# A change to a kernel

A Trainium2 kernel in raw Bass. Each change is traced through the code before it is run; then its result is given, and at the end why.

## The inputs

From the reference program:

~~~python
D_MODEL = 1024
BATCH = 1
SEQ = 1024
DEPTH = 2
N_MIXERS = 2
N_LRU_LAYERS = (DEPTH + N_MIXERS - 1) // N_MIXERS
N_RWKV_LAYERS = DEPTH // N_MIXERS
D_RNN = 1280
LRU_BLOCKS = 10
LRU_BLOCK = D_RNN // LRU_BLOCKS
CONV_WIDTH = 4
LRU_C = 8.0
LRU_MIN_RAD = 0.9
LRU_MAX_RAD = 0.999
RW_HEAD = 64
RW_HEADS = D_MODEL // RW_HEAD
LORA_DECAY = 64
LORA_AAA = 64
LORA_MV = 32
LORA_GATE = 160
N_SHIFT_MIX = 6
RW_GN_EPS = 64e-5
D_FF = ((8 * D_MODEL // 3 + 255) // 256) * 256
D_PLE = 256
RMS_EPS = 1e-6
_first_inputs = first_inputs
_narrow_inputs = first_inputs
DEPTH_2 = 1
D_MIX = D_MODEL
D_SSM = D_MIX // 2
D_ATTN = D_MIX // 2
SSM_GROUP_CH = 16
SSM_GROUPS = D_SSM // SSM_GROUP_CH
SSM_STATE = 64
HEAD_DIM = 64
N_HEADS = D_ATTN // HEAD_DIM
KV_HEADS = 2
Q_PER_KV = N_HEADS // KV_HEADS
WINDOW = 128
BLOCK = 128
EPS = 1e-6
SPLIT_SIZES = (D_SSM, D_SSM, N_HEADS * HEAD_DIM, KV_HEADS * HEAD_DIM, KV_HEADS * HEAD_DIM, D_ATTN)
D_IN = sum(SPLIT_SIZES)
def setup_inputs(seed=0):
    out = dict(first_inputs(seed))
    for name, value in second_inputs(seed + 1).items():
        if name != "x":
            out[name + "_2"] = value
    return out
def setup_inputs(seed=0):
    import zlib
    import numpy as np
    out = dict(_drawn_inputs(seed))
    spreads = {}
    factors = {'ssm_b_glu_2': 8.0, 'attn_sinks_2': 3.68, 'pl_b_gate_2': 8.0}
    for name, (base, spread) in spreads.items():
        noise = np.random.default_rng([zlib.crc32(name.encode()), seed]).standard_normal(out[name].shape)
        drawn = base * np.exp(spread * noise) if base else spread * noise
        out[name] = jnp.asarray(drawn.astype(out[name].dtype))
    for name, factor in factors.items():
        out[name] = (out[name] * factor).astype(out[name].dtype)
    return out
~~~

## The kernel

This version passes the check below. Parts that the changes do not touch are left out, as marked.

~~~python
from contextlib import ExitStack
import concourse.bass as bass
import numpy as np
from concourse import mybir
F32 = mybir.dt.float32
F32R = mybir.dt.float32r
BF16 = mybir.dt.bfloat16
ACT = mybir.ActivationFunctionType
ALU = mybir.AluOpType
AXX = mybir.AxisListType.X
P = 128
T = 1024
D = 1024
KD = D // P
HALF = 512
NT = T // P
# ... lines 17 to 21 left out
RMS_EPS = 1e-6
# ... lines 23 to 38 left out
STREAM = [("hawk_in", 20, 1024, 1280), ("hawk_out", 8, 1280, 1280)]
# ... lines 40 to 51 left out
        self.sem = ctx.enter_context(nc.semaphore(name))
        self.base = 0
class Chain:
    def __init__(self, ctx, nc, name):
        self.sem = ctx.enter_context(nc.semaphore(name))
        self.at = 0
    def link(self, eng, ins):
        ins.then_inc(self.sem, 1)
        self.at = self.at + 1
        eng.wait_ge(self.sem, self.at)
    def enter(self, i, per, first=0):
        self.base = self.at
        self.at = i * per + (self.base - first * per)
    def leave(self, per, times):
        self.at = self.base + per * times
class Shared:
    pass
def col(g, name, i=0):
    c = VCOL[name]
    return g.vec[:, bass.ds(c + i, 1)] if not isinstance(i, int) else g.vec[:, c + i:c + i + 1]
def load_blocks(sp, g, k, q):
    name, n, *width = STREAM[k]
    first = g.first_block[k]
# ... lines 75 to 79 left out
    first = g.first_block[k]
# ... lines 81 to 89 left out
def stream_phase(sp, pool, nc, g, k):
    pairs = STREAM[k][1] // 2
# ... lines 92 to 97 left out
def keep_busy(nc, g, b, n):
    rows = g.ident[:].bitcast(BF16).rearrange("p (o s) -> p o s", o=1).broadcast_to([P, 2, 2 * P])
    for _ in range(n):
        nc.tensor.matmul(g.ps[:, b, :], g.ident[:, 0:P // 2].bitcast(BF16), rows, start=True, stop=True)
def product(nc, g, s, units, xh, xl, acc, at=0, ready=None, start=True, stop=True):
    for kt in range(units):
# ... lines 104 to 111 left out
def paired(pe, nc, g, first, units, xh, xl, acc, tail=None, between=None, lead=0):
# ... lines 113 to 115 left out
    for kt in range(units):
# ... lines 117 to 125 left out
def alone(pe, nc, g, first, units, xh, xl, acc, lead=0, at=0, between=None, last_at=None):
# ... lines 127 to 134 left out
def banks(g, b):
    return g.ps[:, b:b + 2, :]
def flat(ap):
    return ap.rearrange("p a b -> p (a b)")
def norm_act(act, nc, g, src, tmp, summed=False, between=None):
    if not summed:
        for kt in range(KD):
            if kt >= 2:
                act.wait_ge(g.sq_used.sem, g.sq_used.base + kt - 1)
            act.wait_ge(g.src_loaded[kt].sem, 16)
            nc.scalar.activation(tmp.sq[:, kt % 2, :], src[:, kt, :], ACT.Square).then_inc(g.sq_ready.sem, 1)
    act.wait_ge(g.ms_ready.sem, g.ms_ready.base + 1)
    nc.scalar.activation(tmp.root[:], tmp.ms[:], ACT.Sqrt).then_inc(g.root_ready.sem, 1)
    if between is not None:
        between()
    act.wait_ge(g.bc_done.sem, g.bc_done.base + 1)
    nc.scalar.activation(tmp.rstd[:], flat(banks(g, 6)), ACT.Copy).then_inc(g.rstd_ready.sem, 1)
def norm_dve(dve, nc, g, tmp, summed=False):
    if not summed:
        for kt in range(KD):
            dve.wait_ge(g.sq_ready.sem, g.sq_ready.base + kt + 1)
            if kt == 0:
                ins = nc.vector.tensor_copy(g.sumsq[:], tmp.sq[:, 0, :])
            else:
                dve.wait_ge(g.sq_used.sem, g.sq_used.base + kt)
                ins = nc.vector.tensor_tensor(g.sumsq[:], g.sumsq[:], tmp.sq[:, kt % 2, :], ALU.add)
            ins.then_inc(g.sq_used.sem, 1)
    dve.wait_ge(g.ss_done.sem, g.ss_done.base + 1)
    nc.vector.tensor_scalar(tmp.ms[:], g.ps[:, 6, 0:NT], 1.0 / D, RMS_EPS, ALU.mult, ALU.add).then_inc(g.ms_ready.sem, 1)
    dve.wait_ge(g.root_ready.sem, g.root_ready.base + 1)
    g.chain_dve.link(dve, nc.vector.reciprocal(tmp.inv[:], tmp.root[:]))
    for j in range(NT):
        ins = nc.vector.tensor_scalar(tmp.diag[:, j, :], g.ident[:], tmp.inv[:, j:j + 1], None, ALU.mult)
    ins.then_inc(g.diag_ready.sem, 1)
def norm_pe(pe, nc, g, tmp):
    sums_pe(pe, nc, g)
    spread_pe(pe, nc, g, tmp)
# ... lines 172 to 174 left out
        ins = nc.tensor.matmul(g.ps[:, 6, j:j + 1], g.sumsq[:, j * P:(j + 1) * P], g.ones[:, 0:1], start=True, stop=True)
# ... lines 176 to 180 left out
    for hf in (0, 1):
        ins = nc.tensor.matmul(g.ps[:, 6 + hf, :], g.ones[:], flat(tmp.diag[:, 4 * hf:4 * hf + 4, :]), start=True, stop=True)
    ins.then_inc(g.bc_done.sem, 1)
def norm_advance(g):
    for s, n in ((g.sq_ready, KD), (g.sq_used, KD), (g.ms_ready, 1), (g.root_ready, 1), (g.ss_done, 1),
                 (g.diag_ready, 1), (g.bc_done, 1), (g.rstd_ready, 1)):
        s.base += n
def norm_temps(ctx, nc, g):
    t = Shared()
    t.sq = ctx.enter_context(nc.sbuf_tensor(g.name("sq"), [P, 2, T], F32))
    small = ctx.enter_context(nc.sbuf_tensor(g.name("norm_small"), [P, 3 * NT], F32))
    norm_views(t, g, small)
    return t
def norm_views(t, g, small):
    t.ms, t.root, t.inv = (small[:, n * NT:(n + 1) * NT] for n in range(3))
    t.rstd = t.sq[:, 0, :]
    t.diag = g.sumsq[:].rearrange("p (j q) -> p j q", j=NT)
    t.xn = (t.sq[:, 1, :], g.sumsq[:])
def normed_dve(dve, nc, g, gain, tmp, xh, xl, summed=False, between=None):
# ... lines 200 to 203 left out
    def lo(kt):
        dve.wait_ge(g.xhi_ready.sem, g.xhi_ready.base + kt + 1)
        nc.vector.tensor_tensor(xl[:, kt, :], tmp.xn[kt % 2], xh[:, kt, :].bitcast(F32), ALU.subtract).then_inc(g.x_split.sem, 1)
    for kt in range(KD):
# ... lines 208 to 213 left out
def normed_act(act, nc, g, tmp, xh, summed=False, between=None):
    norm_act(act, nc, g, g.h, tmp, summed, between)
    for kt in range(KD):
# ... lines 217 to 223 left out
def deferred_act(act, nc, g, gain, tmp, xh, between=None):
    for kt in range(KD):
# ... lines 226 to 234 left out
    for kt in range(KD):
# ... lines 236 to 256 left out
    for kt in range(KD):
# ... lines 258 to 260 left out
def last_blocks_dve(dve, nc, g, sq, rows, add, before=0):
    for kt in range(KD):
# ... lines 263 to 272 left out
        ins = nc.vector.tensor_scalar(tmp.diag[:, j, :], g.ident[:], tmp.inv[:, j:j + 1], None, ALU.mult)
# ... lines 274 to 277 left out
        for hf in (0, 1):
            last = nc.tensor.matmul(acc[:, hf, :], w[:, s, c:c + P], x[:, hf, :], start=start and n == 0, stop=stop and n == 2)
    return last
def carry_wait(nc, g):
    nc.scalar.activation(g.gap[:, 1:2], g.ones[:, 0:1], ACT.Copy)
def clear_sum(dve, nc, g):
    g.chain_dve.link(dve, nc.vector.memset(g.sumsq[:], 0.0))
def sum_square(dve, nc, g, q, s, sq, before=0):
    dve.wait_ge(g.sq_used.sem, q * 2 + (g.sq_used.base + before + s))
    dve.wait_ge(g.sq_ready.sem, q * 2 + (g.sq_ready.base + before + s + 1))
    nc.vector.tensor_tensor(g.sumsq[:], g.sumsq[:], sq[:, s, :], ALU.add).then_inc(g.sq_used.sem, 1)
def split_dve(dve, nc, g, src, xh, xl, n):
    for kt in range(n):
# ... lines 291 to 293 left out
    for kt in range(n):
# ... lines 295 to 297 left out
def split_pair(ctx, nc, g, n):
    hi = ctx.enter_context(nc.sbuf_tensor(g.name("xh"), [P, n, T], F32R))
    lo = ctx.enter_context(nc.sbuf_tensor(g.name("xl"), [P, n, T], F32R))
    return hi, lo
def dense_pe(pe, nc, g, k, units, xh, xl, lead, rest, together=False):
    first = g.first_block[k]
    pairs = STREAM[k][1] // 2
# ... lines 305 to 309 left out
        paired(pe, nc, g, first, units, xh, xl, (banks(g, 0), banks(g, 2)), lead=lead)
    else:
        alone(pe, nc, g, first, units, xh, xl, banks(g, 0), lead=lead).then_inc(g.block_done.sem, 1)
# ... lines 313 to 317 left out
def hawk(nc, g):
    with ExitStack() as ctx:
        prod = ctx.enter_context(nc.sbuf_tensor("lru_prod", [P, KR, T], F32))
# ... lines 321 to 326 left out
def rwkv(nc, g):
    with ExitStack() as ctx:
        nxt = ctx.enter_context(nc.sbuf_tensor("rw_next", [P, 10, T], F32))
        small = ctx.enter_context(nc.sbuf_tensor("rw_small", [P, KD + NC], F32))
# ... lines 331 to 336 left out
        ple(nc, g, block, m, 1, total=True)
# ... lines 338 to 343 left out
    m.stage = placed(nc, g, "ffn_stage", [P, 2, T], 120)
    m.eh, m.el = (placed(nc, g, n, [P, 3, HALF], 128 + 6 * k, F32R) for k, n in enumerate(("ffn_wh", "ffn_wl")))
    m.wsum = placed(nc, g, "ffn_wsum", [P, 2, HALF], 140)
    m.tmp = Shared()
    m.tmp.sq = placed(nc, g, "sq", [P, 2, T], 144)
    norm_views(m.tmp, g, placed(nc, g, "norm_small", [P, 3 * NT], 152))
    operands = lambda even, odd, sums: {B11: even[:, 0], T4_: even[:, 1], B21: odd[:, 0], B22: odd[:, 1], T2_: sums[:, 0], T3_: sums[:, 1], T1_: sums[:, 2]}
    m.hi, m.lo = operands(m.xh_even, m.xh_odd, m.xh_sums), operands(m.xl_even, m.xl_odd, m.xl_sums)
# ... lines 352 to 354 left out
    m.ffn_rows.hi, m.ffn_rows.lo = ([(even, odd)[kt % 2][:, :, kt // 2, :] for kt in range(KD)] for even, odd in ((m.xh_even, m.xh_odd), (m.xl_even, m.xl_odd)))
# ... lines 356 to 358 left out
    m.ple_rows.hi, m.ple_rows.lo = [m.tile_hi[i] for i in free], [m.tile_lo[i] for i in free]
    m.ph, m.pl = (placed(nc, g, n, [P, 2, T], 112 + 8 * k, F32R) for k, n in enumerate(("ple_ph", "ple_pl")))
    m.pt = placed(nc, g, "ple_pt", [P, 2, T], 128)
    m.ple_rstd = placed(nc, g, "ple_rstd", [P, T], 136)
    m.sg = placed(nc, g, "ple_sg", [P, 2, T], 64)
    m.gained = placed(nc, g, "ple_gained", [P, 2, T], 72)
    m.gt = placed(nc, g, "ple_gt", [P, T], 88)
    m.gained_sum = placed(nc, g, "ple_gained_sum", [P, T], 92)
    return m
def hawk_in(nc, g, prod):
    k = g.phase["hawk_in"]
    first = g.first_block[k]
    ch = g.chain_dve
    with ExitStack() as ctx:
        xh, xl = split_pair(ctx, nc, g, KD)
        sb = lambda name, shape, dt=F32: ctx.enter_context(nc.sbuf_tensor(g.name(name), shape, dt))
# ... lines 375 to 380 left out
        tmp = Shared()
        tmp.sq = buf[:, 0:2, :]
        small = sb("lru_small", [P, 3 * NT + 8 * KR])
        norm_views(tmp, g, small)
        rstd = prod[:, KR - 1, :]
# ... lines 386 to 515 left out
        for s_, n in ((g.lam_abs, 1), (g.lam_exp, 1), (g.sp_ready, 1), (g.hhi_ready, KR), (g.sg_ready, KR), (g.xhi_ready, KD),
                      (g.x_split, KD), (g.xc_ready, KR), (g.rch_ready, KR), (g.rc_split, KR), (g.r_ready, KR),
                      (g.gates_read, KR), (g.a_ready, KR), (g.q_ready, KR), (g.root2_ready, KR), (g.prod_ready, KR)):
# ... lines 519 to 521 left out
    first = g.first_block[k]
    xh, xl = (placed(nc, g, n, [P, KR, T], 64 + 40 * at, F32R) for at, n in enumerate(("hawk_xh", "hawk_xl")))
    m.ffn_rows.after = KR
# ... lines 525 to 550 left out
    first = g.first_block[k]
    att = placed(nc, g, "rw_att", [P, KD, T], 0)
    xh, xl = (placed(nc, g, n, [P, KD, T], 64 + 32 * at, F32R) for at, n in enumerate(("rw_o_xh", "rw_o_xl")))
    m.ffn_rows.after = KD
    @block.sync
    def _(sp):
        for kt in range(KD):
# ... lines 558 to 578 left out
def add_to_h(dve, nc, g, first, s, q, acc=0):
    dve.wait_ge(g.block_done.sem, q * 2 + (first + s + 1))
    ht = g.h[:, q * 2 + s, :] if isinstance(q, int) else flat(g.h[:, bass.ds(q * 2 + s, 1), :])
# ... lines 582 to 588 left out
def ffn(nc, g, block, mem, layer):
    k_in = g.phase[f"ffn_in{layer}"]
    first = g.first_block[k_in]
# ... lines 592 to 596 left out
    rows, nxt = mem.ffn_rows, mem.ple_rows
    eh, el, wsum, part, stage, tmp = mem.eh, mem.el, mem.wsum, mem.part, mem.stage, mem.tmp
    nxt.after = KD + 2
    rstd = [tmp.rstd[:, hf * HALF:(hf + 1) * HALF] for hf in (0, 1)]
    sg, hid = tmp.sq[:, 1, :], g.sumsq[:]
# ... lines 602 to 673 left out
    def _(pool):
        def add(out, a, b, op):
            nc.gpsimd.tensor_tensor(out, a, b, op).then_inc(g.weight_sum.sem, 1)
        def low(m, n):
            hi, lo = slot(n)
# ... lines 679 to 708 left out
    def _(pe):
        def combined(m, n, acc, ready=None):
            hi, lo = slot(n)
# ... lines 712 to 745 left out
        for kt in range(KD):
# ... lines 747 to 753 left out
        for kt in range(KD):
# ... lines 755 to 870 left out
    def _(dve):
        ch = g.chain_dve
        def gained(out, kt, part, less):
# ... lines 874 to 901 left out
        def gate(m, hf, factor):
            if hf == 0:
                dve.wait_ge(g.product_done.sem, prods(m, A12))
                dve.wait_ge(g.half_ready.sem, m * 2 + (g.half_ready.base - 1))
                nc.vector.tensor_tensor(gated[0], acc[A12], t1, ALU.add).then_inc(g.gate_sum.sem, 1)
            else:
                dve.wait_ge(g.product_done.sem, prods(m, S4_))
                dve.wait_ge(g.fourth_part.sem, m + g.fourth_part.base)
                nc.vector.tensor_tensor(gated[1], acc[S4_], u2, ALU.add).then_inc(g.gate_sum.sem, 1)
            dve.wait_ge(g.gate_sum.sem, m * 2 + (g.gate_sum.base + hf + 1))
            nc.vector.tensor_tensor(gated[hf], gated[hf], factor[hf], ALU.mult).then_inc(g.gate_part.sem, 1)
# ... lines 913 to 946 left out
        dve.wait_ge(g.rstd_ready.sem, g.rstd_ready.base + 1)
        dve.wait_ge(g.block_done.sem, first + 1)
        nc.vector.tensor_tensor(sg, flat(banks(g, 0)), tmp.rstd, ALU.mult).then_inc(g.gate_part.sem, 2)
# ... lines 950 to 955 left out
        nc.vector.tensor_tensor(sg, sg, tmp.rstd, ALU.mult).then_inc(g.gate_done.sem, 2)
        dve.wait_ge(g.gate_done.sem, g.gate_done.base + 2)
        dve.wait_ge(g.block_done.sem, first + 2)
        nc.vector.tensor_tensor(hid, flat(banks(g, 2)), sg, ALU.mult).then_inc(g.half_ready.sem, 2)
# ... lines 960 to 1003 left out
        with dve.Fori(1, KD // 2 - 1) as q:
# ... lines 1005 to 1013 left out
        for n in (0, 1):
            dve.wait_ge(g.xhi_ready.sem, g.xhi_ready.base + KD + n + 1)
            nc.vector.tensor_tensor(mem.pl[:, n, :], mem.pt[:, n, :], mem.ph[:, n, :].bitcast(F32), ALU.subtract).then_inc(g.x_split.sem, 1)
        with dve.Fori(0, KD // 2) as q:
# ... lines 1018 to 1021 left out
        last_blocks_dve(dve, nc, g, tmp.sq, nxt, lambda kt: add_to_h(dve, nc, g, first_out[2], kt % 2, kt // 2), KD)
    norm_advance(g)
    for s_, n in ((g.xhi_ready, KD), (g.x_split, KD), (g.row_scaled, KD // 2), (g.t_raw, KD), (g.t_high, 16), (g.t_low, 16),
# ... lines 1025 to 1029 left out
        s_.base += n
def ple(nc, g, block, mem, layer, total=False):
    k = g.phase[f"ple{layer}"]
    first = g.first_block[k]
    rows, tmp, ph, pl = mem.ple_rows, mem.tmp, mem.ph, mem.pl
    rstd, sg, gt, gained, gained_sum = mem.ple_rstd[:], mem.sg, mem.gt[:], mem.gained, mem.gained_sum
# ... lines 1036 to 1042 left out
    def _(pe):
        def gate(s, kt, acc):
            return unit(nc, g, s, kt, rows.hi[kt], rows.lo[kt], acc, kt == 0, kt == KD - 1)
        def embedding(s, acc):
            return product(nc, g, s, 2, ph, pl, acc, at=KD)
        pe.wait_ge(g.w_split.sem, first + 1)
        pe.wait_ge(g.acc_free.sem, first - 1)
        for kt in range(KD):
# ... lines 1051 to 1053 left out
            gate(0, kt, banks(g, 0))
        pe.wait_ge(g.acc_free.sem, first)
        embedding(0, banks(g, 2)).then_inc(g.block_done.sem, 1)
        spread_pe(pe, nc, g, tmp)
        pe.wait_ge(g.w_split.sem, first + 2)
        for kt in range(KD):
# ... lines 1060 to 1075 stand in the diff
            for n, src in enumerate((g.sumsq, gained_sum)):
                for j in range(NT):
                    last = nc.tensor.matmul(g.ps[:, 6, n * NT + j:n * NT + j + 1], src[:, j * P:(j + 1) * P], g.ones[:, 0:1], start=True, stop=True)
            last.then_inc(g.totals_done.sem, 1)
    @block.scalar
    def _(act):
        act.wait_ge(g.ms_ready.sem, g.ms_ready.base + 1)
# ... lines 1083 to 1098 stand in the diff
        diag_dve(dve, nc, g, tmp)
        dve.wait_ge(g.rstd_ready.sem, g.rstd_ready.base + 1)
# ... lines 1101 to 1131 stand in the diff
RW_W, RW_A, RW_G, RW_R, RW_K, RW_V = range(6)
DECAY = -float(np.exp(-0.5))
LEVELS = (2, 4, 8, 16)
# ... lines 1135 to 1154 left out
LORAS = [("rw_w", 1, ACT.Tanh, "w0", RW_W), ("rw_a", 1, ACT.Copy, "a0", RW_A), ("rw_g", 2, ACT.Sigmoid, None, RW_G)]
# ... lines 1156 to 1163 left out
def rw_mixes(nc, g, nxt, small):
    with ExitStack() as ctx:
        sb = lambda name, shape, dt=F32: ctx.enter_context(nc.sbuf_tensor(g.name(name), shape, dt))
        xn = nxt[:].rearrange("p n t -> p (n t)")[:, 10 * T - KD * (1 + T):].rearrange("p (k t) -> p k t", k=KD)
# ... lines 1168 to 1172 left out
        stage = sb("rw_stage", [P, 2, T])
# ... lines 1174 to 1176 left out
        reset, tiny, norm_eps = core_constants(g)
        by_chunk = lambda ap: ap.rearrange("p (c t) -> p c t", c=NC)
        halves = lambda ap: ap.rearrange("p (a b) -> p a b", a=2)
# ... lines 1180 to 1188 stand in the diff
        nth_hidden = lambda n: SPLIT_AT[NL] + AHEAD if n == NL else SPLIT_AT[n + 1] - 1
        low_count = lambda i, kt: g.x_split.base + nth(i, kt) + 1
        hidden_low_count = lambda n: g.x_split.base + nth_hidden(n) + 1
        stored = lambda i, q: 64 * i + 16 * q
        with nc.Block(no_gpsimd_drain=True) as block:
            @block.sync
            def _(sp):
                def load(name, q, s):
                    k = g.phase[name]
                    sp.wait_ge(g.w_split.sem, g.first_block[k] + 2 * q + s - 1)
                    sp.dma_start(g.wraw[:, s, 0:STREAM[k][2 + s]], g.wdram[name][s][q]).then_inc(g.w_loaded[s].sem, 16)
                def store(i, ms):
                    for m in ms:
                        sp.wait_ge(g.lora_read.sem, g.lora_read.base + i * KD + m + 1)
                        sp.dma_start(g.rw_dram[LORAS[i][4], m % 2][m // 2], stage[:, m % 2, :]).then_inc(g.kept[m % 2].sem, 16)
# ... lines 1204 to 1236 left out
            def _(pe):
# ... lines 1238 to 1257 left out
                def hidden(i):
                    parts = LORAS[i][1]
                    pe.wait_ge(g.w_split.sem, first_of(i) + 2 * parts)
# ... lines 1261 to 1263 left out
                    down(i, 0, kt)
                def head_sum(src, b):
# ... lines 1266 to 1279 stand in the diff
                    up(i, 0)
                    up(i, 1)
                    pe.wait_ge(g.w_split.sem, first_of(i + 1) + 1)
# ... lines 1283 to 1287 left out
                pe.wait_ge(g.w_split.sem, first_of(2) + 2)
# ... lines 1289 to 1291 left out
                keep_busy(nc, g, 7, 12)
# ... lines 1293 to 1295 left out
                keep_busy(nc, g, 3, 14)
                for i in (3, 4, 5):
                    first = first_of(i)
                    def block(q, s):
                        pe.wait_ge(g.w_split.sem, q * 2 + (first + s + 1))
                        pe.wait_ge(g.acc_free.sem, q * 2 + (first + s - 1))
                        return product(nc, g, s, KD, xh, xl, banks(g, 2 * s))
                    pe.wait_ge(g.w_split.sem, first + 1)
# ... lines 1304 to 1307 left out
                    if i < 5:
                        with pe.Fori(1, KD // 2 - 1) as q:
# ... lines 1310 to 1322 left out
                    pe.wait_ge(g.w_split.sem, first + KD)
# ... lines 1324 to 1328 left out
                keep_busy(nc, g, KEY_BANK, 16)
            @block.scalar
            def _(act):
                def shifted(i, kt):
                    if i == 0:
                        act.wait_ge(g.rows_normed.sem, g.rows_normed.base + kt + 1)
# ... lines 1335 to 1338 left out
                    nc.scalar.activation(mix[kt % 3], xn[:, kt, 0:T], ACT.Copy, scale=coef[:, 0, MIXES[i], kt:kt + 1]).then_inc(g.shifted.sem, 1)
# ... lines 1340 to 1344 left out
                def keep(i, q, s):
                    first = first_of(i)
                    act.wait_ge(g.block_done.sem, q * 2 + (first + s + 1))
                    act.wait_ge(g.kept[s].sem, q * 16 + (g.kept[s].base + stored(i, 0)))
                    nc.scalar.activation(stage[:, s, :], flat(banks(g, 2 * s)), ACT.Copy).then_inc(g.acc_free.sem, 1)
# ... lines 1350 to 1356 stand in the diff
                    act.wait_ge(g.block_done.sem, first + s + 1)
                    if n:
                        act.wait_ge(g.x_split.sem, hidden_low_count(n - 1))
                    if n == NL:
                        act.wait_ge(g.kept[1].sem, g.kept[1].base + stored(2, 0))
                    nc.scalar.activation(hid[n], flat(banks(g, 2 * s)), func).then_inc(g.acc_free.sem, 1)
# ... lines 1363 to 1365 left out
                def output(i, m):
# ... lines 1367 to 1375 left out
                    if bias:
                        nc.scalar.activation(stage[:, s, :], flat(out), ACT.Sigmoid, bias=col(g, bias, m)).then_inc(g.lora_read.sem, 1)
                    else:
                        nc.scalar.activation(stage[:, s, :], flat(out), ACT.Copy).then_inc(g.lora_read.sem, 1)
# ... lines 1380 to 1416 left out
                for i in (3, 4, 5):
                    if i < 5:
                        with act.Fori(0, KD // 2 - 1) as q:
# ... lines 1420 to 1431 left out
                    else:
# ... lines 1433 to 1435 left out
                        nc.scalar.activation(kk, kx, ACT.Copy, scale=col(g, "k_k", 0))
                        nc.scalar.activation(t1, kx, ACT.Square, scale=col(g, "k_k", 0)).then_inc(g.kksq_ready.sem, 1)
                        act.wait_ge(g.scanned.sem, g.scanned.base + 1)
                        nc.scalar.activation(e1, c, ACT.Exp, scale=DECAY)
                        nc.scalar.activation(e2, c, ACT.Exp, scale=-DECAY).then_inc(g.risen.sem, 1)
# ... lines 1441 to 1444 left out
                        nc.scalar.activation(c, a, ACT.Identity, scale=col(g, "k_a", 0), bias=k_rest[:, 0:1]).then_inc(g.blend_ready.sem, 1)
                        nc.scalar.activation(sw, sw, ACT.Exp, scale=DECAY).then_inc(g.exp_ready.sem, 1)
                        keep(i, 1, 1)
                        act.wait_ge(g.kksum_done.sem, g.kksum_done.base + 1)
                        nc.scalar.activation(key_rates, key_rates, ACT.Ln, scale=float(HD), bias=tiny).then_inc(g.kklog_ready.sem, 1)
                        act.wait_ge(g.kklog_ready.sem, g.kklog_ready.base + 1)
                        nc.scalar.activation(key_rates, key_rates, ACT.Exp, scale=-0.5).then_inc(g.kkinv_ready.sem, 1)
                        with act.Fori(2, KD // 2) as q:
# ... lines 1453 to 1455 left out
            def _(dve):
                ch = g.chain_dve
                gain = g.vec[:, VCOL["norm_mix1"]:VCOL["norm_mix1"] + KD].rearrange("p (o k) -> p o k", o=1).broadcast_to([P, 6, KD])
                mu = g.vec[:, VCOL["mu0"]:VCOL["mu0"] + 6 * KD].rearrange("p (o k) -> p o k", o=6)
                nc.vector.memset(xn[:, :, 0:1], 0.0)
                ch.link(dve, nc.vector.tensor_tensor(coef[:, 0], mu, gain, ALU.mult))
                nc.vector.tensor_tensor(coef[:, 1], gain, coef[:, 0], ALU.subtract)
                nc.vector.memset(tiny, 1e-37)
                nc.vector.memset(norm_eps, GN_EPS)
# ... lines 1465 to 1475 stand in the diff
                def hidden_low(n):
                    dve.wait_ge(g.xhi_ready.sem, g.xhi_ready.base + nth_hidden(n) + 1)
                    nc.vector.tensor_tensor(ll[:, n % 2, :], hid[n], lh[:, n % 2, :].bitcast(F32), ALU.subtract).then_inc(g.x_split.sem, 1)
                row(0)
                row(1)
                for i, n in enumerate(MIXES):
                    for kt in range(KD):
                        dve.wait_ge(g.shifted.sem, g.shifted.base + i * KD + kt + 1)
                        nc.vector.scalar_tensor_tensor(mix[kt % 3], xn[:, kt, 1:1 + T], coef[:, 1, n, kt:kt + 1], mix[kt % 3],
# ... lines 1485 to 1502 left out
                nc.vector.scalar_tensor_tensor(c, r, col(g, "r_k", 0), kx, ALU.mult, ALU.mult).then_inc(g.rk_ready.sem, 1)
                dve.wait_ge(g.kkinv_ready.sem, g.kkinv_ready.base + 1)
# ... lines 1505 to 1511 stand in the diff
                      (g.mask_loaded, 16)):
            s_.base += n
def rw_core(nc, g, nxt, small):
    with ExitStack() as ctx:
        sb = lambda name, shape, dt=F32: ctx.enter_context(nc.sbuf_tensor(g.name(name), shape, dt))
# ... lines 1517 to 1523 left out
        Nlow, Nc = (by_tile(level[:, 0, n * HALF:(n + 1) * HALF]) for n in (0, 1))
        Nm = by_tile(level[:, 1, :])
        GU = level[:].rearrange("p h (j s) -> p h j s", j=NT)
        inv = sb("rw_inverse", [P, 6, HALF])
        D, DTc = (by_tile(inv[:, n, :]) for n in (0, 1))
        X, DT = (by_tile(inv[:, n:n + 2, :].rearrange("p a b -> p (a b)")) for n in (2, 4))
# ... lines 1530 to 1534 left out
        at, bt, kt, rt = (now[:, n, :] for n in range(4))
        y1, ht, y2 = (end[:, n, :] for n in range(3))
        bonus = [end[:, n, :] for n in (3, 4)]
        gg = g.sumsq[:]
# ... lines 1539 to 1551 left out
        block_bank = lambda b: g.ps[:, b, 0:HALF // 2].rearrange("p (j s) -> p j s", j=NT)
        twice = lambda ap: ap.rearrange("p j (o s) -> p j o s", o=1).broadcast_to([P, NT, 2, BLK])
        halved = lambda ap: ap.rearrange("p j (a s) -> p j a s", a=2)
        quarters = [slice(n * BLK, (n + 1) * BLK) for n in range(4)]
        bank = lambda b: g.ps[:, b, :].rearrange("p (j s) -> p j s", j=NT)
        pair = lambda b: g.ps[:, b:b + 2, :].rearrange("p c (j s) -> p c j s", j=NT)
        both = lambda b: g.ps[:, b:b + 2, :].rearrange("p h (j s) -> p (h j) s", j=NT)
# ... lines 1559 to 1570 left out
        with nc.Block(no_gpsimd_drain=True) as block:
            @block.sync
            def _(sp):
# ... lines 1574 to 1582 left out
                def gate(m):
                    if m:
                        sp.wait_ge(g.att_stored.sem, g.att_stored.base + 16 * m)
                    sp.dma_start(gg, g.rw_tile[RW_G][m]).then_inc(g.gate_loaded.sem, 16)
# ... lines 1587 to 2120 left out
NH = 8
WIN = 2 * P
MASKED = -1e30
U_, Q_, KEY_, VAL_, ZS_, ZA_ = 0, 4, 8, 9, 10, 14
NPROJ = 18
# ... lines 2126 to 2141 left out
        rows, at, cols = key
        first = at.start if isinstance(at, slice) else at
# ... lines 2144 to 2146 left out
def second_block(nc, g):
    with ExitStack() as ctx:
        low = ctx.enter_context(nc.sbuf_tensor("b2_low", [P, KD, T], F32))
        with ExitStack() as mid:
            proj = Slots(low, mid.enter_context(nc.sbuf_tensor("b2_high", [P, NPROJ - KD, T], F32)))
# ... lines 2152 to 2161 left out
def b2_in(nc, g, proj, t):
    k = g.phase["b2_in"]
    first = g.first_block[k]
    with ExitStack() as ctx:
        xh, xl = split_pair(ctx, nc, g, KD)
        gains = ctx.enter_context(nc.sbuf_tensor(g.name("b2_gains"), [P, KD], F32))
        small = ctx.enter_context(nc.sbuf_tensor(g.name("b2_small"), [P, 6, NT], F32))
        ms, root, inv1, ms2, inv2, inv = (small[:, n, :] for n in range(6))
        diag = g.sumsq[:].rearrange("p (j q) -> p j q", j=NT)
        diag1 = proj[:, NPROJ - 1, :].rearrange("p (j q) -> p j q", j=NT)
        rstd, rstd1 = g.sumsq[:], proj[:, NPROJ - 2, :]
        ch = g.chain_dve
        with nc.Block(no_gpsimd_drain=True) as block:
# ... lines 2175 to 2224 left out
            def _(dve):
# ... lines 2226 to 2229 left out
                def lo(kt):
# ... lines 2231 to 2258 left out
                        nc.vector.scalar_tensor_tensor(g.h[:, kt, :], g.h[:, kt, :], col(g, "norm_final", kt), rstd1, ALU.mult, ALU.mult).then_inc(g.rows_normed.sem, 1)
# ... lines 2260 to 2279 left out
def attention(nc, g, proj, t):
    with ExitStack() as ctx:
        sb = lambda name, shape, dt=F32: ctx.enter_context(nc.sbuf_tensor(g.name(name), shape, dt))
# ... lines 2283 to 2286 left out
        diag = sb("at_diag", [P, NH, P])
# ... lines 2288 to 2450 left out
    link = lambda ins: ch.link(dve, ins)
# ... lines 2452 to 2464 left out
def s5_small(ctx, nc, g, t):
    sb = lambda name, shape, dt=F32: ctx.enter_context(nc.sbuf_tensor(g.name(name), shape, dt))
# ... lines 2467 to 2472 left out
def s5_buffers(ctx, nc, g, t):
    sb = lambda name, shape, dt=F32: ctx.enter_context(nc.sbuf_tensor(g.name(name), shape, dt))
# ... lines 2475 to 2479 left out
    t.kt = sb("s5_kernel", [P, HALF])
# ... lines 2481 to 2485 left out
    link = lambda ins: g.chain_dve.link(dve, ins)
# ... lines 2487 to 2493 left out
    link = lambda ins: g.chain_dve.link(dve, ins)
# ... lines 2495 to 2505 left out
    link = lambda ins: g.chain_dve.link(dve, ins)
# ... lines 2507 to 2518 left out
        ins = nc.vector.tensor_tensor(out, t.t0, t.den, ALU.mult)
# ... lines 2520 to 2523 left out
    link = lambda ins: g.chain_dve.link(dve, ins)
# ... lines 2525 to 2531 left out
        ins = nc.vector.tensor_tensor(split(t.bb[:, part, :]), t0, t1, op)
# ... lines 2533 to 2537 left out
    link = lambda ins: g.chain_pool.link(pool, ins)
# ... lines 2539 to 2542 left out
        ins = nc.gpsimd.tensor_copy(split(t.lamb[:, part, :]), wide(x))
# ... lines 2544 to 2554 left out
        ins = nc.gpsimd.tensor_tensor(t.ct[:, e + 1, 1].rearrange("p s c -> p (s c)"), p0[:, 1, :], p1[:, 0, :], ALU.subtract)
# ... lines 2556 to 2570 left out
    link = lambda ins: g.chain_pool.link(pool, ins)
# ... lines 2572 to 2589 left out
def s5(nc, g, proj, t):
    with ExitStack() as ctx:
        sb = lambda name, shape, dt=F32: ctx.enter_context(nc.sbuf_tensor(g.name(name), shape, dt))
# ... lines 2593 to 2699 left out
def glu(nc, g, proj):
    k = g.phase["glu"]
    first = g.first_block[k]
    n = 4
    with ExitStack() as ctx:
        xh, xl = split_pair(ctx, nc, g, n)
        sg = ctx.enter_context(nc.sbuf_tensor(g.name("glu_sg"), [P, T], F32))
# ... lines 2707 to 2735 left out
def b2_out(nc, g, proj):
    k = g.phase["b2_out"]
    first = g.first_block[k]
    src = proj[:, ZS_:ZS_ + KD, :]
    sq = proj[:, KEY_:KEY_ + 2, :]
# ... lines 2741 to 2772 left out
def post(nc, g, proj):
    k = g.phase["pl"]
    first = g.first_block[k]
    with ExitStack() as ctx:
        sb = lambda name, shape, dt=F32: ctx.enter_context(nc.sbuf_tensor(g.name(name), shape, dt))
        xh, xl = split_pair(ctx, nc, g, KD)
        ph, pl = split_pair(ctx, nc, g, 2)
        pt = sb("pt", [P, 2, T])
        sg = pt
        tmp = Shared()
        small = sb("post_small", [P, 3 * NT])
        tmp.sq = sb("post_rows", [P, 2, T])
        norm_views(tmp, g, small)
        rstd, gt = tmp.sq[:, 0, :], tmp.sq[:, 1, :]
        with nc.Block(no_gpsimd_drain=True) as block:
# ... lines 2788 to 2838 left out
            def _(dve):
# ... lines 2840 to 2844 left out
                def lo(kt):
# ... lines 2846 to 2853 left out
                with dve.Fori(0, KD // 2) as q:
                    g.chain_dve.enter(q, 2)
                    for s in (0, 1):
                        dve.wait_ge(g.sg_ready.sem, q * 2 + (g.sg_ready.base + s + 1))
                        g.chain_dve.link(dve, nc.vector.tensor_tensor(gt, flat(banks(g, 4 * s + 2)), sg[:, s, :], ALU.mult))
                        ht = flat(g.h[:, bass.ds(q * 2 + s, 1), :])
# ... lines 2860 to 2895 left out
def make_signals(ctx, nc, g):
# ... lines 2897 to 2901 left out
    g.w_split = signal("w_split")
    g.block_done = signal("block_done")
    g.acc_free = signal("acc_free")
# ... lines 2905 to 2909 left out
    g.rows_normed = signal("rows_normed")
    g.h_added = signal("h_added")
    g.rows_scaled = signal("rows_scaled")
    g.gate_scaled = signal("gate_scaled")
    g.gained_ready = signal("gained_ready")
    g.gained_used = signal("gained_used")
# ... lines 2916 to 3029 left out
    g.lamt_done = signal("lamt_done")
    g.lamt_read = signal("lamt_read")
    g.ct_ready = signal("ct_ready")
# ... lines 3033 to 3058 left out
    g.half_ready = g.lamb_ready
    g.hidden_stored = g.bias_loaded
# ... lines 3061 to 3066 stand in the diff
    with ExitStack() as ctx:
        g = Shared()
        make_signals(ctx, nc, g)
# ... lines 3070 to 3083 left out
        g.phase = {ph[0]: n for n, ph in enumerate(STREAM)}
        g.first_block, at = [], 2
        for ph in STREAM:
            g.first_block.append(at)
            at += ph[1]
        g.w_loaded = [Signal(ctx, nc, f"w_loaded{s}") for s in (0, 1)]
        g.kept = [Signal(ctx, nc, f"kept{s}") for s in (0, 1)]
        g.chain_dve = Chain(ctx, nc, "dve_chain")
# ... lines 3092 to 3095 left out
        g.whi = ctx.enter_context(nc.sbuf_tensor("whi", [P, 2, WMAX], F32R))
        g.wlo = ctx.enter_context(nc.sbuf_tensor("wlo", [P, 2, WMAX], F32R))
        g.sumsq = ctx.enter_context(nc.sbuf_tensor("sum_of_squares", [P, T], F32))
        g.vec = ctx.enter_context(nc.sbuf_tensor("vectors", [P, NV], F32))
        g.ident = ctx.enter_context(nc.sbuf_tensor("ident", [P, P], F32))
        g.ones = ctx.enter_context(nc.sbuf_tensor("ones", [P, P], F32))
        g.count_start = ctx.enter_context(nc.sbuf_tensor("count_start", [P, 3], F32))
        g.ps = ctx.enter_context(nc.psum_tensor("ps", [P, 8, HALF], F32))
# ... lines 3104 to 3117 left out
def _weights(i):
    w = {}
    def pairs(name, a):
# ... lines 3121 to 3199 left out
~~~

## The check

Each version is built for the chip and then run in the instruction-level simulator with its race detector on. The run must end, and the outputs must be finite and agree with the reference within bounds. A version can fail by a data race, a semaphore race, a deadlock, NaN or inf, wrong values, a read of memory that it has not written, or a refusal by the build. The simulator fills memory that was never written with NaN and refuses most reads of bytes that still belong to an earlier tile. The race detector takes semaphore waits and drains, with what follows from them, as order. Queue order serves between TensorE's matmuls and transposes, except in the row-tile case below; on another engine it does not order a compute instruction's write after an earlier compute instruction's read, whatever the distance. It also counts as data races, when nothing orders them, two engines on one PSUM bank and 32-partition quadrant, reads included; two matmuls from different row tiles of one tiling mode into one bank and quadrant; and two Pool instructions in which different Q7 cores both read or both write the same 16 partitions, the cores being counted from each operand's start partition. A wait on an engine's compute instruction covers its earlier compute instructions. Most reads of SBUF or PSUM bytes last written under another tensor's name are refused, padding included.

## Change 1, to the kernel above

~~~diff
--- before.py
+++ after.py
@@ -1060,16 +1060,48 @@
             gate(1, kt, banks(g, 4))
         pe.wait_ge(g.rstd_ready.sem, g.rstd_ready.base + 1)
         embedding(1, banks(g, 6)).then_inc(g.block_done.sem, 1)
-        with pe.Fori(1, KD // 2) as q:
+        def whole_block(q, s):
+            pe.wait_ge(g.w_split.sem, q * 2 + (first + s + 1))
+            pe.wait_ge(g.acc_free.sem, q * 2 + (first + s - 1))
+            for kt in range(KD):
+                gate(s, kt, banks(g, 4 * s))
+            embedding(s, banks(g, 4 * s + 2)).then_inc(g.block_done.sem, 1)
+        def half_unit(kt, hi, lo, bank, hf, start, stop):
+            for n, (w, x) in enumerate(((g.whi, hi), (g.whi, lo), (g.wlo, hi))):
+                last = nc.tensor.matmul(g.ps[:, bank + hf, :], w[:, 1, kt * P:(kt + 1) * P], x, start=start and n == 0, stop=stop and n == 2)
+            return last
+        def half_sums(hf):
+            pe.wait_ge(g.sq_used.sem, g.sq_used.base + 2 * KD + hf)
+            for j in range(4 * hf, 4 * hf + 4):
+                last = nc.tensor.matmul(g.ps[:, 0, j:j + 1], g.sumsq[:, j * P:(j + 1) * P], g.ones[:, 0:1], start=True, stop=True)
+            last.then_inc(g.ss_done.sem, 1)
+        def half_spread(hf):
+            pe.wait_ge(g.diag_ready.sem, g.diag_ready.base + 2 + hf)
+            nc.tensor.matmul(g.ps[:, 2 + hf, :], g.ones[:], flat(tmp.diag[:, 4 * hf:4 * hf + 4, :]), start=True, stop=True).then_inc(g.bc_done.sem, 1)
+        with pe.Fori(1, KD // 2 - (0 if total else 1)) as q:
             for s in (0, 1):
-                pe.wait_ge(g.w_split.sem, q * 2 + (first + s + 1))
-                pe.wait_ge(g.acc_free.sem, q * 2 + (first + s - 1))
+                whole_block(q, s)
+        if not total:
+            whole_block(KD // 2 - 1, 0)
+            pe.wait_ge(g.w_split.sem, first + KD)
+            pe.wait_ge(g.acc_free.sem, first + KD - 2)
+            for hf in (0, 1):
+                cut = slice(hf * HALF, (hf + 1) * HALF)
                 for kt in range(KD):
-                    gate(s, kt, banks(g, 4 * s))
-                embedding(s, banks(g, 4 * s + 2)).then_inc(g.block_done.sem, 1)
-        pe.wait_ge(g.acc_free.sem, first + KD - 1)
-        keep_busy(nc, g, 0, 26)
+                    last = half_unit(kt, rows.hi[kt][:, hf, :], rows.lo[kt][:, hf, :], 4, hf, kt == 0, kt == KD - 1)
+                last.then_inc(g.tail_gate.sem, 1)
+                if hf:
+                    pe.wait_ge(g.acc_free.sem, first + KD - 1)
+                    half_sums(0)
+                for e in (0, 1):
+                    last = half_unit(KD + e, ph[:, e, cut], pl[:, e, cut], 6, hf, e == 0, e == 1)
+                last.then_inc((g.block_done if hf else g.tail_given).sem, 1)
+            half_sums(1)
+            half_spread(0)
+            half_spread(1)
         if total:
+            pe.wait_ge(g.acc_free.sem, first + KD - 1)
+            keep_busy(nc, g, 0, 26)
             pe.wait_ge(g.acc_free.sem, first + KD)
             pe.wait_ge(g.sq_used.sem, g.sq_used.base + 2 * KD)
             pe.wait_ge(g.gained_used.sem, g.gained_used.base + KD)
@@ -1083,16 +1115,31 @@
         nc.scalar.activation(tmp.root, tmp.ms, ACT.Sqrt).then_inc(g.root_ready.sem, 1)
         act.wait_ge(g.bc_done.sem, g.bc_done.base + 1)
         nc.scalar.activation(rstd, flat(banks(g, 6)), ACT.Copy).then_inc(g.rstd_ready.sem, 1)
-        with act.Fori(0, KD // 2) as q:
+        def whole_block(q, s):
+            act.wait_ge(g.gate_scaled.sem, q * 2 + (g.gate_scaled.base + s + 1))
+            nc.scalar.activation(sg[:, s, :], sg[:, s, :], ACT.Sigmoid).then_inc(g.sg_ready.sem, 1)
+            act.wait_ge(g.acc_free.sem, q * 2 + (first + s + 1))
+            carry_wait(nc, g)
+            ht = flat(g.h[:, bass.ds(q * 2 + s, 1), :])
+            nc.scalar.activation(tmp.sq[:, s, :], ht, ACT.Square).then_inc(g.sq_ready.sem, 1)
+            if total:
+                nc.scalar.activation(gained[:, s, :], ht, ACT.Square, scale=col(g, "norm_final", q * 2 + s)).then_inc(g.gained_ready.sem, 1)
+        with act.Fori(0, KD // 2 - (0 if total else 1)) as q:
             for s in (0, 1):
-                act.wait_ge(g.gate_scaled.sem, q * 2 + (g.gate_scaled.base + s + 1))
-                nc.scalar.activation(sg[:, s, :], sg[:, s, :], ACT.Sigmoid).then_inc(g.sg_ready.sem, 1)
-                act.wait_ge(g.acc_free.sem, q * 2 + (first + s + 1))
-                carry_wait(nc, g)
-                ht = flat(g.h[:, bass.ds(q * 2 + s, 1), :])
-                nc.scalar.activation(tmp.sq[:, s, :], ht, ACT.Square).then_inc(g.sq_ready.sem, 1)
-                if total:
-                    nc.scalar.activation(gained[:, s, :], ht, ACT.Square, scale=col(g, "norm_final", q * 2 + s)).then_inc(g.gained_ready.sem, 1)
+                whole_block(q, s)
+        if not total:
+            whole_block(KD // 2 - 1, 0)
+            for hf in (0, 1):
+                cut, few = slice(hf * HALF, (hf + 1) * HALF), slice(4 * hf, 4 * hf + 4)
+                act.wait_ge(g.gate_scaled.sem, g.gate_scaled.base + KD + hf)
+                nc.scalar.activation(sg[:, 1, cut], sg[:, 1, cut], ACT.Sigmoid).then_inc(g.sg_ready.sem, 1)
+                if hf:
+                    act.wait_ge(g.acc_free.sem, first + KD)
+                else:
+                    act.wait_ge(g.tail_added.sem, g.tail_added.base + 1)
+                nc.scalar.activation(tmp.sq[:, 1, cut], g.h[:, KD - 1, cut], ACT.Square).then_inc(g.sq_ready.sem, 1)
+                act.wait_ge(g.ms_ready.sem, g.ms_ready.base + 2 + hf)
+                nc.scalar.activation(tmp.root[:, few], tmp.ms[:, few], ACT.Sqrt).then_inc(g.root_ready.sem, 1)
     @block.vector
     def _(dve):
         stats_dve(dve, nc, g, tmp)
@@ -1101,31 +1148,77 @@
         if total:
             g.chain_dve.link(dve, nc.vector.memset(gained_sum[:], 0.0))
         clear_sum(dve, nc, g)
-        with dve.Fori(0, KD // 2) as q:
+        def whole_block(q, s):
+            dve.wait_ge(g.block_done.sem, q * 2 + (first + s + 1))
+            dve.wait_ge(g.acc_free.sem, q * 2 + (first + s))
+            nc.vector.tensor_tensor(sg[:, s, :], flat(banks(g, 4 * s)), rstd, ALU.mult).then_inc(g.gate_scaled.sem, 1)
+            dve.wait_ge(g.sg_ready.sem, q * 2 + (g.sg_ready.base + s + 1))
+            g.chain_dve.link(dve, nc.vector.tensor_tensor(gt, flat(banks(g, 4 * s + 2)), sg[:, s, :], ALU.mult))
+            ht = flat(g.h[:, bass.ds(q * 2 + s, 1), :])
+            nc.vector.tensor_tensor(ht, gt, ht, ALU.add).then_inc(g.acc_free.sem, 1)
+            sum_square(dve, nc, g, q, s, tmp.sq, KD)
+            if total:
+                dve.wait_ge(g.gained_used.sem, q * 2 + (g.gained_used.base + s))
+                dve.wait_ge(g.gained_ready.sem, q * 2 + (g.gained_ready.base + s + 1))
+                nc.vector.tensor_tensor(gained_sum[:], gained_sum[:], gained[:, s, :], ALU.add).then_inc(g.gained_used.sem, 1)
+        pairs = KD // 2 - (0 if total else 1)
+        with dve.Fori(0, pairs) as q:
             g.chain_dve.enter(q, 2)
             for s in (0, 1):
-                dve.wait_ge(g.block_done.sem, q * 2 + (first + s + 1))
-                dve.wait_ge(g.acc_free.sem, q * 2 + (first + s))
-                nc.vector.tensor_tensor(sg[:, s, :], flat(banks(g, 4 * s)), rstd, ALU.mult).then_inc(g.gate_scaled.sem, 1)
-                dve.wait_ge(g.sg_ready.sem, q * 2 + (g.sg_ready.base + s + 1))
-                g.chain_dve.link(dve, nc.vector.tensor_tensor(gt, flat(banks(g, 4 * s + 2)), sg[:, s, :], ALU.mult))
-                ht = flat(g.h[:, bass.ds(q * 2 + s, 1), :])
-                nc.vector.tensor_tensor(ht, gt, ht, ALU.add).then_inc(g.acc_free.sem, 1)
-                sum_square(dve, nc, g, q, s, tmp.sq, KD)
-                if total:
-                    dve.wait_ge(g.gained_used.sem, q * 2 + (g.gained_used.base + s))
-                    dve.wait_ge(g.gained_ready.sem, q * 2 + (g.gained_ready.base + s + 1))
-                    nc.vector.tensor_tensor(gained_sum[:], gained_sum[:], gained[:, s, :], ALU.add).then_inc(g.gained_used.sem, 1)
-            g.chain_dve.leave(2, KD // 2)
+                whole_block(q, s)
+            g.chain_dve.leave(2, pairs)
+        cut = lambda hf: slice(hf * HALF, (hf + 1) * HALF)
+        few = lambda hf: slice(4 * hf, 4 * hf + 4)
+        def tail_scale(hf):
+            dve.wait_ge(g.tail_gate.sem, g.tail_gate.base + hf + 1)
+            nc.vector.tensor_tensor(sg[:, 1, cut(hf)], g.ps[:, 4 + hf, :], rstd[:, cut(hf)], ALU.mult).then_inc(g.gate_scaled.sem, 1)
+        def tail_add(hf):
+            if hf:
+                dve.wait_ge(g.block_done.sem, first + KD)
+            else:
+                dve.wait_ge(g.tail_given.sem, g.tail_given.base + 1)
+            dve.wait_ge(g.sg_ready.sem, g.sg_ready.base + KD + hf)
+            g.chain_dve.link(dve, nc.vector.tensor_tensor(gt[:, cut(hf)], g.ps[:, 6 + hf, :], sg[:, 1, cut(hf)], ALU.mult))
+            ht = g.h[:, KD - 1, cut(hf)]
+            nc.vector.tensor_tensor(ht, gt[:, cut(hf)], ht, ALU.add).then_inc((g.acc_free if hf else g.tail_added).sem, 1)
+        def tail_square(hf):
+            dve.wait_ge(g.sq_used.sem, g.sq_used.base + 2 * KD + hf - 1)
+            dve.wait_ge(g.sq_ready.sem, g.sq_ready.base + 2 * KD + hf)
+            nc.vector.tensor_tensor(g.sumsq[:, cut(hf)], g.sumsq[:, cut(hf)], tmp.sq[:, 1, cut(hf)], ALU.add).then_inc(g.sq_used.sem, 1)
+        def tail_mean(hf):
+            dve.wait_ge(g.ss_done.sem, g.ss_done.base + 2 + hf)
+            nc.vector.tensor_scalar(tmp.ms[:, few(hf)], g.ps[:, 0, few(hf)], 1.0 / D, RMS_EPS, ALU.mult, ALU.add).then_inc(g.ms_ready.sem, 1)
+        def tail_diag(hf):
+            dve.wait_ge(g.root_ready.sem, g.root_ready.base + 2 + hf)
+            g.chain_dve.link(dve, nc.vector.reciprocal(tmp.inv[:, few(hf)], tmp.root[:, few(hf)]))
+            for j in range(4 * hf, 4 * hf + 4):
+                ins = nc.vector.tensor_scalar(tmp.diag[:, j, :], g.ident[:], tmp.inv[:, j:j + 1], None, ALU.mult)
+            ins.then_inc(g.diag_ready.sem, 1)
+        if not total:
+            whole_block(KD // 2 - 1, 0)
+            tail_scale(0)
+            tail_add(0)
+            tail_square(0)
+            tail_scale(1)
+            tail_mean(0)
+            tail_add(1)
+            tail_diag(0)
+            tail_square(1)
+            tail_mean(1)
+            tail_diag(1)
     norm_advance(g)
     g.xhi_ready.base += KD + 2
     g.x_split.base += KD + 2
+    g.p_loaded.base += 16
     g.sg_ready.base += KD
     g.gate_scaled.base += KD
-    g.p_loaded.base += 16
     if total:
         g.gained_ready.base += KD
         g.gained_used.base += KD
+    else:
+        for s_, n in ((g.sg_ready, 1), (g.gate_scaled, 1), (g.sq_ready, KD + 1), (g.sq_used, KD + 1), (g.ms_ready, 2), (g.root_ready, 2), (g.ss_done, 2),
+                      (g.diag_ready, 2), (g.bc_done, 2), (g.tail_gate, 2), (g.tail_given, 1), (g.tail_added, 1)):
+            s_.base += n
 HD = 64
 CH = 64
 NC = T // CH
@@ -1180,9 +1273,6 @@
         KEY_BANK, BONUS_BANK = 4, 6
         key_rates = banks(g, KEY_BANK)
         hid = [g.sumsq[:], g.sumsq[:], g.sumsq[:], stage[:, 1, :]]
-        tmp = Shared()
-        tmp.sq = stage
-        norm_views(tmp, g, sb("norm_small", [P, 3 * NT]))
         first_of = lambda i: g.first_block[g.phase[(LORAS + DENSE)[i][0]]]
         mixed_count = lambda i, kt: g.xn_ready.base + i * KD + kt + 1
         nth = lambda i, kt: SPLIT_AT[i] + kt + (1 if i == NL and kt >= AHEAD else 0)
@@ -1266,14 +1356,13 @@
                     for hf in (0, 1):
                         last = nc.tensor.matmul(g.ps[:, b + hf, :], head_mean[:], src[:, hf * HALF:(hf + 1) * HALF], start=True, stop=True)
                     return last
-                norm_pe(pe, nc, g, tmp)
-                keep_busy(nc, g, 0, 40)
+                keep_busy(nc, g, 0, 18)
                 pe.wait_ge(g.w_split.sem, first_of(0) + 1)
                 pe.wait_ge(g.acc_free.sem, first_of(0) - 1)
                 for kt in range(KD):
                     pe.wait_ge(g.x_split.sem, low_count(0, kt))
                     down(0, 0, kt)
-                    keep_busy(nc, g, 3, 4)
+                    keep_busy(nc, g, 7, 4)
                 for i in (0, 1):
                     keep_busy(nc, g, 3, 16)
                     hidden(i)
@@ -1350,7 +1439,6 @@
                     act.wait_ge(g.acc_free.sem, q * 2 + (first + s + 1))
                     kept = DENSE[i - NL][1]
                     act.dma_start(g.rw_dram[kept, s][q], stage[:, s, :]).then_inc(g.kept[s].sem, 16)
-                norm_act(act, nc, g, g.h, tmp, summed=True)
                 def hidden_layer(n, s, func):
                     i = min(n, 2)
                     first = first_of(i)
@@ -1465,11 +1553,10 @@
                 nc.vector.tensor_scalar(k_rest, g.vec[:, VCOL["k_a"]:VCOL["k_a"] + KD], -1.0, 1.0, ALU.mult, ALU.add).then_inc(g.rest_ready.sem, 1)
                 ch.link(dve, nc.vector.memset(reset, 1.0))
                 ch.link(dve, nc.vector.memset(by_chunk(reset)[:, :, 0:1], 0.0))
-                norm_dve(dve, nc, g, tmp, summed=True)
-                dve.wait_ge(g.rstd_ready.sem, g.rstd_ready.base + 1)
+                dve.wait_ge(g.bc_done.sem, g.bc_done.base)
                 def row(kt):
                     if kt < KD:
-                        nc.vector.tensor_tensor(xn[:, kt, 1:1 + T], g.h[:, kt, :], tmp.rstd, ALU.mult).then_inc(g.rows_normed.sem, 1)
+                        nc.vector.tensor_tensor(xn[:, kt, 1:1 + T], g.h[:, kt, :], flat(banks(g, 2)), ALU.mult).then_inc(g.rows_normed.sem, 1)
                 def low(i, kt):
                     dve.wait_ge(g.xhi_ready.sem, g.xhi_ready.base + nth(i, kt) + 1)
                     nc.vector.tensor_tensor(xl[:, kt, :], mix[kt % 3], xh[:, kt, :].bitcast(F32), ALU.subtract).then_inc(g.x_split.sem, 1)
@@ -1505,7 +1592,6 @@
                 nc.vector.scalar_tensor_tensor(halves(kk), key_rates, 1e12, halves(kk), ALU.min, ALU.mult).then_inc(g.unit_ready.sem, 1)
                 dve.wait_ge(g.unit_ready.sem, g.unit_ready.base + 1)
                 nc.vector.tensor_tensor(a, a, kk, ALU.mult)
-        norm_advance(g)
         for s_, n in ((g.xn_ready, 6 * KD), (g.shifted, 6 * KD), (g.xhi_ready, SPLIT_AT[-1]), (g.x_split, SPLIT_AT[-1]),
                       (g.lora_done, NL * (KD - 1)), (g.lora_read, NL * KD), (g.kept[0], stored(6, 0)), (g.kept[1], stored(6, 0)),
                       (g.source_read, 4 * (KD - 1)), (g.rows_normed, KD),
@@ -3061,6 +3147,9 @@
     g.tile_loaded = [g.bc_loaded, g.bu_read, g.rot_ready]
     g.tile_high = g.lamt_done
     g.tile_low = g.lamt_read
+    g.tail_gate = g.lamt_done
+    g.tail_given = g.lamt_read
+    g.tail_added = g.ct_ready
     g.tile_used = g.ct_ready
     g.quarters_loaded = [g.kt_done, g.turn_ready]
 def build(nc, x_dram, p_dram, vec_dram, const, wdram, out_dram):
~~~

### Trace

1. Hunks in order.
   - ple PE: `whole_block`, `half_unit`, `half_sums` and `half_spread` are added. For `not total`, block 7 is cut into halves in banks 4/5 (gate) and 6/7 (embedding), sums go to bank 0, spreads to banks 2/3.
   - ple ACT: block 7 becomes two halves, each with sigmoid, square and root.
   - ple DVE: `tail_scale/add/square/mean/diag`; base advances change.
   - rw_mixes: `tmp`, `norm_small`, `norm_pe`, `norm_act`, `norm_dve` and `norm_advance` go. Rows read `banks(g, 2)`. `keep_busy` moves from bank 3 to 7 during `down(0, 0, kt)`.
   - Signals: `tail_gate`, `tail_given` and `tail_added` alias `lamt_done`, `lamt_read` and `ct_ready`.

2. Block coverage, KD = 8. PE runs blocks 0 and 1 by hand, `Fori(1, 3)` covers 2..5, `whole_block(3, 0)` is 6, the tail is 7. ACT and DVE run `Fori(0, 3)` for 0..5, then 6, then 7. Chain: two links per trip, `leave(2, 3)` adds 6, then static links. The three engines agree.

3. Is block 7 allowed into banks 4..7? It waits `acc_free >= first + 6`, which is block 5 freed, as block n needs `first + n - 1`. Weights: `w_split >= first + 8`, the n + 1 rule. `block_done` is raised only by the second half's embedding, the last reader of weight slot 1, so a refill keyed on it cannot come early. Columns `kt * P` and `(KD + e) * P` of slot 1 match `at=KD`.

4. Semaphore values, with b as each base.
   - `gate_scaled`: 7 whole blocks, then b+8 and b+9; ACT waits `base + KD + hf`. `sg_ready` has the same shape.
   - `sq_ready` and `sq_used` enter at b+8 and reach b+15 after block 6. `tail_square(0)` waits used b+15 and ready b+16 and makes used b+16; `tail_square(1)` waits b+16 and b+17 and makes b+17. `half_sums` waits b+16 and b+17.
   - `ms`, `root`, `ss`, `diag` and `bc` are at b+1 after the gate norm, then b+2 and b+3, as waited.
   
   Advances: `norm_advance` gives 8 and 1; the else branch adds 9 to the squares and 2 to the others; `gate_scaled` and `sg_ready` get 8 + 1. `rstd_ready` rises only once in ple and rw no longer raises it, which fits the removed `norm_advance`. Every base equals its count.

5. Can the tail deadlock? PE: gate 0, embedding 0, gate 1, then `half_sums(0)` before embedding 1. `half_sums(0)` needs `tail_square(0)`, which needs ACT square 0, `tail_added`, embedding 0 and sigmoid 0: all earlier on PE. DVE then does `tail_scale(1)` (gate 1, issued before `half_sums(0)`) and `tail_mean(0)`. ACT's root 0 needs that mean, then sigmoid 1 follows. `tail_add(1)` needs embedding 1 and sigmoid 1. `tail_diag(0)` needs root 0. `tail_square(1)` needs ACT square 1 after `acc_free first + 8`. `half_sums(1)`, mean 1, root 1, diag 1 and both spreads follow. The order is acyclic.

6. PSUM conflicts.
   - Gate half 0 is read from bank 4 while PE writes 5 and 6; embedding half 0 from bank 6 while PE writes 5. Separate banks do not collide; the Trainium skill's PSUM page makes the bank and quadrant the unit.
   - Bank 0: `half_sums(0)` follows `acc_free >= first + 7`, so block 6's reads have ended. Could `half_sums(1)` write bank 0 while `tail_mean(0)` reads it? It waits used b+17 from `tail_square(1)`, which stands after `tail_mean(0)` on DVE; the wait covers the earlier one. The same skill page says `first_mm` clears bits and not data, so columns 0..3 would survive anyway.
   - Banks 2 and 3 follow the same block 6 wait.

7. `tmp.diag` is a view of `g.sumsq`. Does `tail_diag(0)` overwrite sums still in use? It writes columns 0..511, read by `half_sums(0)`; `tail_mean(0)` has waited for `ss_done` b+2, after that read and, through `sq_used`, after `tail_square(0)`. Columns 512..1023 remain for `tail_square(1)`; `tail_diag(1)` comes after `ss_done` b+3. The shared bytes are handed over properly.

8. Small buffers. `tmp.inv[:, few]` is rewritten after the earlier `diag_dve` reads: DVE waited `rstd_ready`, behind `bc_done` and `diag_ready`. The `reciprocal` is linked before its use as a scalar, which the skill's VectorE page requires of a same-engine read. ACT's rewrite of `root` follows `bc_done`. `gt` is rewritten in `tail_add(0)` after block 6's `sum_square`, whose `sq_ready` follows the `acc_free` of gt's reader. `tmp.sq[:, 1]` was last read for block 5; ACT waits a later DVE instruction. `h` halves are disjoint, and static addresses are used, without `carry_wait`, behind direct waits.

9. rw_mixes. `wait_ge(g.bc_done.sem, g.bc_done.base)`: the base already includes both spreads, so banks 2 and 3 hold the full row. The row op has one PSUM input and one SBUF input, legal on VectorE. Last `h` half: `tail_add(1)` to ACT square to `sq_ready`, waited in `tail_square(1)`.

   Removed waits: `coef[:, 1]` and the `xn` memset precede linked memsets, and one link covers them. ACT's first use of `xn` is behind `rows_normed`.

10. Banks 2 and 3 stay live until row 7. `keep_busy` 0 and 7 avoid them; `down(0, 0, kt)` lands where `hidden_layer` reads, `banks(g, 2 * s)`, with s = 0 apparently (its body is left out). Is the following `keep_busy(nc, g, 3, 16)` too early? PE has waited `low_count(0, 7)`; `low(0, 7)` follows the mix of row 7, whose `shifted` waited `rows_normed + 8`. Row 7 is finished. Bank 0 at rw entry: PE already waited `diag_ready` b+3, past `tail_mean(1)`. Bank 7's last reader, `tail_add(1)`, also lies before that.

11. Aliased signals. `lamt_done`, `lamt_read` and `ct_ready` are three different objects, used through their base and advanced by 2, 1 and 1. Whether ffn leaves the `tile_*` bases exact stands in lines left out. `hid[0]` over `g.sumsq` is written by ACT after `block_done`, behind both spreads on PE.

12. Weighing: no fault follows from the printed lines. The riskiest accesses are `half_sums(1)` into bank 0, closed by the wait on `tail_square(1)`, and the long-lived rows in banks 2/3, closed by `low_count(0, 7)`. Residual risk lies in the hidden base advances of the aliases. The version is expected to pass.

Verdict before the run: it passes the check (chance of passing: 83 in 100).

### Result

The version passed the check. It also gave the right result on a Trainium2 chip.

## Why change 1 passed

A near version failed with a data race:

~~~text
PsumBankConflict: PSUM bank conflict (core 0): PE WRITE(ps) and the earlier DVE READ(ps) both use PSUM bank 3, partitions 0-31, and nothing orders them: the earlier instruction is DVE instruction #683 and engine PE is only synchronized with DVE instructions through #681.
Prior Instruction I-6899 : DVE TensorTensor out=[dt.float32@rw_next_set+6141:[[10240, 128], [1, 1024]]] in=[dt.float32@h_set+4096:[[8192, 128], [1, 1024]], dt.float32@ps_set+1024:[[4096, 128], [1, 1024]]] op=AluOpType.mult  update:S[rows_normed]++1
[cut]
~~~

From that version to this one:

~~~diff
--- before.py
+++ after.py
@@ -1363,5 +1363,5 @@
                     pe.wait_ge(g.x_split.sem, low_count(0, kt))
                     down(0, 0, kt)
-                    keep_busy(nc, g, 3, 4)
+                    keep_busy(nc, g, 7, 4)
                 for i in (0, 1):
                     keep_busy(nc, g, 3, 16)
~~~

The easiest place to break is the new row read. After the norm leaves `rw_mixes`, `row(kt)` takes its factor from `flat(banks(g, 2))`, so PSUM banks 2 and 3 stay live until row 7 has been read. PE is meanwhile already in the `down(0, 0, kt)` loop, whose only printed DVE wait per trip is `low_count(0, kt)`. That wait does not order the row reads that stand after `low(0, kt)` on DVE.

The line that holds it is `keep_busy(nc, g, 7, 4)`: the filler goes to bank 7. That bank's last reader, `tail_add(1)`, is behind the `diag_ready` wait that PE has passed.

The near version kept bank 3 there. Its message pairs a PE write with DVE instruction #683, ordered only through #681. The input `h_set+4096` is row 4 and `ps_set+1024` over 1024 elements is banks 2 and 3, so #683 is `row(4)`. Which `keep_busy` trip made the write is not printed; likely an early one.

The later `keep_busy(nc, g, 3, 16)` is safe. PE has by then waited `low_count(0, 7)`, and that `low` stands behind row 7 on DVE. The rule, one bank and quadrant shared by two engines without order, comes from the message and from the skill's PSUM page, which lists it as a hardware error.

The trace in hindsight. The forecast was right. Step 10 decided it: it saw that banks 2 and 3 stay live until row 7, that the fillers on 0 and 7 avoid them, and that `low_count(0, 7)` frees bank 3 afterwards. It did not ask what the old bank 3 would have done inside the loop, which the near run shows.

Step 10 guessed where `down(0, 0, kt)` lands, its body being left out; step 11 left the `tile_*` bases open. The pass shows no fault from either in the simulated run, and the chip run gave the right result.

To carry over. When a change makes an engine read a PSUM bank directly instead of a copied SBUF row, check every TensorE write to those banks, filler matmuls included, until the last read that a wait covers; a per-row wait in a loop does not cover the rows read after the instruction it counts.
